# Pooled residual, layer norm, top-4-of-32 expert MLPs, final layer norm

A Trainium2 kernel in Tile, and a series of changes to it. Each change is traced through the code, then its result is given.

The prologue pools tokens over four window sizes, mixes and normalises them into `h`, and routes each token to 4 of 32 experts; `place` gives each token's slot in an expert and `gates` its weight. The main loop streams `w1` and `w2` through four `wpool` slots, computes each expert on 64 gathered slots, and keeps a pair's outputs in a `y` tile whose two planes hold interleaved column blocks. `combine` scatters finished pairs back into `acc` through `s`, the gated one-hot rows that `slot_rows` builds. For the last two pairs four PSUM banks `z` are seeded from `acc` by an identity matmul, and `onto` accumulates into them before `store` normalises and writes out; a conditional `overflow` pass serves experts with more than 64 tokens. The scheduler derives the waits from the recorded reads and writes of each tile, while `tc.issue_after` only fixes issue order on one engine.

## The inputs

The reference program's inputs, by name, type and shape:

~~~text
x: float32 [1, 256, 1024]
meta_tokens: float32 [16, 1024]
pool_w: float32 [1, 4, 256, 256]
pool_scale: float32 [1, 1024]
attn_w_in: float32 [0, 1024, 3088]
attn_b_f: float32 [0, 16]
attn_w_out: float32 [0, 1024, 1024]
ln_g: float32 [1, 2, 1024]
ln_b: float32 [1, 2, 1024]
router_w: float32 [1, 1024, 32]
router_b: float32 [1, 32]
w1: float32 [1, 32, 1024, 2048]
b1: float32 [1, 32, 2048]
w2: float32 [1, 32, 1024, 1024]
b2: float32 [1, 32, 1024]
~~~

## The kernel

This version passes the check below.

~~~python
from contextlib import ExitStack
import concourse.bass as bass
import concourse.tile as tile
from concourse import mybir
from concourse.bass import ds
from concourse.masks import make_identity
from concourse._compat import with_exitstack
F32 = mybir.dt.float32
BF16 = mybir.dt.bfloat16
I32 = mybir.dt.int32
U32 = mybir.dt.uint32
AF = mybir.ActivationFunctionType
ALU = mybir.AluOpType
AX = mybir.AxisListType
P = 128
D = 1024
SEQ = 256
NT = SEQ // P
N_META = 16
WINDOWS = (2, 4, 8, 16)
G = len(WINDOWS)
GD = D // G
E = 32
K = 4
CAP = 64
KC = D // P
LIMIT = 7.0
SWIGLU_ALPHA = 1.702
DN_ALPHA = 2.0 ** 0.25
EPS = 1e-5
W_BUFS = 4
WARM = 4
REST = 8
LEN = N_META + SEQ
AUX = 5 * KC + E + KC * E
@with_exitstack
def moe_trunk(ctx: ExitStack, tc: tile.TileContext, x, pool_w, aux_in, b1_in, w1, w2, w2_last, b2, out):
    nc = tc.nc
    const = ctx.enter_context(tc.tile_pool(name="const", bufs=1))
    small = ctx.enter_context(tc.tile_pool(name="small", bufs=2))
    mid = ctx.enter_context(tc.tile_pool(name="mid", bufs=2))
    wpool = ctx.enter_context(tc.tile_pool(name="wpool", bufs=W_BUFS))
    psum = ctx.enter_context(tc.tile_pool(name="psum", bufs=1, space=bass.MemoryType.PSUM))
    def bank(tag, bufs):
        return psum.tile([P, 512], F32, tag=tag, name=f"ps_{tag}", bufs=bufs)
    def bank_h():
        return bank("h", 2)
    turns = [0, 0]
    def bank_t(i=None):
        if i is None:
            i = turns[0] = 1 - turns[0]
        return bank(f"t{i}", 1)
    def bank_y():
        return bank("y", 1)
    def bank_o(i=None):
        if i is None:
            i = turns[1] = (turns[1] + 1) % 3
        return bank(f"o{i}", 1)
    ident = const.tile([P, P], F32, name="ident")
    make_identity(nc, ident)
    slots = const.tile([P, CAP], F32, name="slots")
    eids = const.tile([P, E], F32, name="eids")
    ones_f = const.tile([P, P], F32, name="ones_f")
    nc.vector.memset(ones_f, 1.0)
    eps_in = const.tile([P, 1], F32, name="eps_in")
    nc.vector.memset(eps_in, EPS / DN_ALPHA ** 2)
    eps_out = const.tile([P, 1], F32, name="eps_out")
    nc.vector.memset(eps_out, EPS)
    root = const.tile([P, 1], F32, name="root")
    ones_b = const.tile([P, P], BF16, name="ones_b")
    nc.vector.memset(ones_b, 1.0)
    before = const.tile([P, P], BF16, name="before")
    h = const.tile([P, NT, D], F32, name="h")
    b2r = const.tile([E + 1, D], F32, name="b2r")
    aux = const.tile([P, AUX], F32, name="aux")
    b1 = const.tile([P, 2 * KC * E], F32, name="b1")
    psT, g0T, b0T, g1T, b1nT = (aux[:, i * KC:(i + 1) * KC] for i in range(5))
    rb = aux[:, 5 * KC:5 * KC + E]
    rw = aux[:, 5 * KC + E:].rearrange("p (k e) -> p k e", e=E)
    b1T = b1.rearrange("p (c e u) -> p c e u", c=KC, u=2)
    gates = const.tile([P, NT, E], F32, name="gates")
    place = const.tile([P, NT, E], F32, name="place")
    over = const.tile([1, 1], I32, name="over")
    def spread(row, i, p):
        for k in range(4):
            spread.last = nc.tensor.matmul(p[:, k * P:(k + 1) * P], rhs=ident, start=True, stop=True,
                                           lhsT=row[:, 4 * i + k:4 * i + k + 1].to_broadcast([P, P]))
        return p
    def columns():
        return [mid.tile([P, KC // 2, 2 * CAP], F32, tag=f"xg{i}", name=f"xg{i}") for i in range(2)]
    def rstd(mv, eps):
        v = small.tile([P, NT], F32, name="ln_v")
        y = small.tile([P, NT], F32, name="ln_y")
        a = small.tile([P, NT], F32, name="ln_a")
        rstd.root = nc.scalar.activation(a, mv[:, :, 1], AF.Sqrt, bias=eps)
        nc.vector.tensor_scalar(v, mv[:, :, 1], eps, -0.5, op0=ALU.add, op1=ALU.mult)
        nc.vector.reciprocal(y, a)
        nc.vector.tensor_mul(a, y, y)
        nc.vector.tensor_mul(a, a, v)
        nc.vector.scalar_tensor_tensor(y, a, 1.5, y, op0=ALU.add, op1=ALU.mult)
        return y
    def dispatch(places, d):
        for t in range(NT):
            nc.vector.tensor_tensor(d[:, t], slots.unsqueeze(1).to_broadcast([P, 2, CAP]),
                                    places[:, t].unsqueeze(2).to_broadcast([P, 2, CAP]), op=ALU.is_equal)
    def gather(d, xg, banks):
        n = KC // len(banks)
        for b, bank_b in enumerate(banks):
            p = bank_b()
            for k in range(b * n, (b + 1) * n):
                for t in range(NT):
                    nc.tensor.matmul(p[:, (k % n) * P:(k % n + 1) * P], lhsT=h[:, t, k * P:(k + 1) * P],
                                     rhs=d[:, t].rearrange("p i s -> p (i s)"), start=(t == 0), stop=(t == NT - 1))
            for k in range(b * n, (b + 1) * n):
                pk = p[:, (k % n) * P:(k % n + 1) * P]
                if k < 4:
                    gx = nc.scalar.activation(xg[0][:, k, :], pk, AF.Identity, scale=g0T[:, k:k + 1],
                                              bias=b0T[:, k:k + 1])
                else:
                    nc.vector.tensor_scalar(xg[1][:, k - 4, :], pk, g0T[:, k:k + 1], b0T[:, k:k + 1],
                                            op0=ALU.mult, op1=ALU.add)
        return gx
    g1_b = const.tile([P, D], F32, name="g1_b")
    b1_b = const.tile([P, D], F32, name="b1_b")
    xg0 = columns()
    d0 = mid.tile([P, NT, 2, CAP], F32, tag="disp", name="d0")
    with tc.tile_pool(name="pro", bufs=1) as pro:
        xT = pro.tile([P, KC, LEN], F32, name="xT")
        zT = xT[:, :, N_META:]
        pw = pro.tile([P, G, 2, GD], F32, name="pw")
        xv = x.rearrange("p (k s) -> p k s", k=KC)
        pv = pool_w.rearrange("p (g c d) -> p g c d", g=G, c=2)
        nc.sync.dma_start(out=aux, in_=aux_in)
        for i in (1, 0):
            nc.sync.dma_start(out=xT[:, 4 * i:4 * i + 4], in_=xv[:, 4 * i:4 * i + 4])
            nc.sync.dma_start(out=pw[:, 2 * i:2 * i + 2], in_=pv[:, 2 * i:2 * i + 2])
        nc.sync.dma_start(out=b1, in_=b1_in)
        nc.scalar.dma_start(out=b2r, in_=b2)
        diff = pro.tile([P, P], F32, name="diff")
        nc.gpsimd.iota(diff, pattern=[[1, P]], base=0, channel_multiplier=-1, allow_small_or_imprecise_dtypes=True)
        nc.gpsimd.iota(slots, pattern=[[1, CAP]], base=0, channel_multiplier=0, allow_small_or_imprecise_dtypes=True)
        nc.gpsimd.iota(eids, pattern=[[1, E]], base=0, channel_multiplier=0, allow_small_or_imprecise_dtypes=True)
        nc.vector.tensor_scalar(before, diff, 0.0, None, op0=ALU.is_gt)
        def warm(n, p):
            for _ in range(n):
                w = nc.tensor.matmul(p, lhsT=ones_f, rhs=ones_f.unsqueeze(1).to_broadcast([P, 4, P]),
                                     start=True, stop=True)
            return w
        w = warm(WARM, bank_t())
        nc.scalar.activation(root, eps_in, AF.Sqrt)
        rg = pro.tile([P, KC, 2 * E], F32, name="rg")
        minus = pro.tile([P, P], F32, name="minus")
        nc.vector.memset(minus, -1.0)
        nc.vector.tensor_tensor(rg[:, :, :E], rw, g0T.unsqueeze(2).to_broadcast([P, KC, E]), op=ALU.mult)
        nc.vector.tensor_tensor(rg[:, :, E:], rw, b0T.unsqueeze(2).to_broadcast([P, KC, E]), op=ALU.mult)
        pc = bank_y()
        with tc.issue_after(w.ins):
            for k in range(KC):
                w = nc.tensor.matmul(pc[:, :2 * E], lhsT=minus, rhs=rg[:, k, :], start=(k == 0), stop=(k == KC - 1))
        with tc.issue_after(w.ins):
            warm(2, bank_t())
        cg = pro.tile([P, 2 * E], F32, name="cg")
        nc.scalar.copy(cg, pc[:, :2 * E])
        psc = pro.tile([P, KC], F32, name="psc")
        for g, wd in enumerate(WINDOWS):
            nc.scalar.mul(psc[:, 2 * g:2 * g + 2], psT[:, 2 * g:2 * g + 2], 1.0 / (wd * DN_ALPHA))
        uT = pro.tile([P, G, 2, SEQ], F32, name="uT")
        def pool(g):
            wd = WINDOWS[g]
            v = xT[:, 2 * g:2 * g + 2]
            n, s = 1, v
            while 2 * n < wd:
                s2 = pro.tile([P, 2, LEN], F32, tag=f"s{n % 3}", name="s2")
                nc.vector.tensor_tensor(s2[:, :, 2 * n - 1:], s[:, :, 2 * n - 1:], s[:, :, n - 1:LEN - n], op=ALU.add)
                s, n = s2, 2 * n
            o, lo = uT[:, g], N_META
            if wd == 2:
                nc.vector.tensor_tensor(o, v[:, :, lo - 1:LEN - 1], v[:, :, lo:], op=ALU.subtract)
            else:
                nc.vector.tensor_tensor(o, s[:, :, lo:], s[:, :, lo - n:LEN - n], op=ALU.add)
                nc.vector.scalar_tensor_tensor(o, v[:, :, lo:], -float(wd), o, op0=ALU.mult, op1=ALU.add)
        def mix(g, p):
            for c2 in range(2):
                for c in range(2):
                    nc.tensor.matmul(p[:, c2 * SEQ:(c2 + 1) * SEQ], lhsT=pw[:, g, c, c2 * P:(c2 + 1) * P],
                                     rhs=uT[:, g, c, :], start=(c == 0), stop=(c == 1))
        def sum_up(g, p):
            for c2 in range(2):
                k = 2 * g + c2
                nc.vector.scalar_tensor_tensor(zT[:, k], p[:, c2 * SEQ:(c2 + 1) * SEQ], psc[:, k:k + 1], zT[:, k],
                                               op0=ALU.mult, op1=ALU.add)
        pz = {g: b() for g, b in ((3, bank_h), (2, bank_h), (1, lambda: bank_o(2)), (0, bank_y))}
        for g in (3, 2, 1, 0):
            pool(g)
            mix(g, pz[g])
            if g == 1:
                sum_up(3, pz[3])
        for g in (2, 1, 0):
            sum_up(g, pz[g])
        nc.vector.tensor_sub(cg[:, E:], rb, cg[:, E:])
        zs = [[bank_t() for _ in range(NT)], [bank_o(t) for t in range(NT)]]
        mv = pro.tile([P, NT, 2], F32, name="mv")
        sts = [pro.tile([P, 2, 6], F32, name=f"st{t}") for t in range(NT)]
        def turn(i):
            for t in range(NT):
                for k in range(4):
                    nc.tensor.transpose(zs[i][t][:, k * P:(k + 1) * P], zT[:, 4 * i + k, t * P:(t + 1) * P], ident)
                nc.vector.bn_stats(sts[t][:, i, :], zs[i][t])
        turn(1)
        pls = [bank_h() for _ in range(NT)]
        for t in range(NT):
            for k in range(4, KC):
                nc.tensor.matmul(pls[t][:, :E], lhsT=zT[:, k, t * P:(t + 1) * P], rhs=rg[:, k, :E],
                                 start=(k == 4), stop=False)
        turn(0)
        for t in range(NT):
            for k in range(4):
                nc.tensor.matmul(pls[t][:, :E], lhsT=zT[:, k, t * P:(t + 1) * P], rhs=rg[:, k, :E],
                                 start=False, stop=(k == 3))
        for t in range(NT):
            nc.vector.bn_aggr(mv[:, t, :], sts[t])
        rs = rstd(mv, eps_in)
        nmr = pro.tile([P, NT], F32, name="nmr")
        nc.vector.scalar_tensor_tensor(nmr, mv[:, :, 0], -1.0, rs, op0=ALU.mult, op1=ALU.mult)
        logits = pro.tile([P, NT, E], F32, name="logits")
        top_v = pro.tile([P, NT, 8], F32, name="top_v")
        top_i = pro.tile([P, NT, 8], U32, name="top_i")
        top_f = pro.tile([P, NT, 8], F32, name="top_f")
        neg = pro.tile([P, NT], F32, name="neg")
        ex = pro.tile([P, NT, K], F32, name="ex")
        exs = pro.tile([P, NT], F32, name="exs")
        eq = pro.tile([P, NT, K, E], F32, name="eq")
        mask = pro.tile([P, NT, E], F32, name="mask")
        mask_b = pro.tile([P, NT, E], BF16, name="mask_b")
        for t in range(NT):
            nc.vector.scalar_tensor_tensor(logits[:, t, :], cg[:, :E], mv[:, t, 0:1], pls[t][:, :E],
                                           op0=ALU.mult, op1=ALU.add)
            nc.vector.scalar_tensor_tensor(logits[:, t, :], logits[:, t, :], rs[:, t:t + 1], cg[:, E:],
                                           op0=ALU.mult, op1=ALU.add)
        for i in range(2):
            for t in range(NT):
                nc.scalar.activation(h[:, t, i * 512:(i + 1) * 512], zs[i][t], AF.Identity,
                                     scale=rs[:, t:t + 1], bias=nmr[:, t:t + 1])
        def last_row(row, dst):
            for i in range(2):
                nc.scalar.copy(dst[:, i * 512:(i + 1) * 512], spread(row, i, bank_y()))
        last_row(g1T, g1_b)
        with tc.issue_after(spread.last.ins):
            warm(1, bank_o(2))
        for t in range(NT):
            nc.vector.max(top_v[:, t, :], logits[:, t, :])
            nc.vector.max_index(top_i[:, t, :], top_v[:, t, :], logits[:, t, :])
        nc.vector.tensor_copy(top_f, top_i)
        for t in range(NT):
            nc.vector.tensor_tensor(eq[:, t], eids.unsqueeze(1).to_broadcast([P, K, E]),
                                    top_f[:, t, :K].unsqueeze(2).to_broadcast([P, K, E]), op=ALU.is_equal)
            nc.vector.tensor_reduce(mask[:, t, :], eq[:, t].rearrange("p k e -> p e k"), axis=AX.X, op=ALU.add)
        nc.vector.tensor_copy(mask_b, mask)
        pp = bank_o(2)
        nc.tensor.matmul(pp[:, 0:E], lhsT=before, rhs=mask_b[:, 0, :], start=True, stop=True)
        nc.tensor.matmul(pp[:, E:2 * E], lhsT=before, rhs=mask_b[:, 1, :], start=True, stop=False)
        nc.tensor.matmul(pp[:, E:2 * E], lhsT=ones_b, rhs=mask_b[:, 0, :], start=False, stop=True)
        nc.tensor.matmul(pp[0:1, 2 * E:3 * E], lhsT=ones_b[:, 0:1], rhs=mask_b[:, 0, :], start=True, stop=False)
        nc.tensor.matmul(pp[0:1, 2 * E:3 * E], lhsT=ones_b[:, 0:1], rhs=mask_b[:, 1, :], start=False, stop=True)
        nc.vector.scalar_tensor_tensor(place, pp[:, :2 * E].rearrange("p (t e) -> p t e", t=NT), 1.0, mask,
                                       op0=ALU.add, op1=ALU.mult)
        nc.vector.tensor_scalar_add(place, place, -1.0)
        dispatch(place[:, :, 0:2], d0)
        gx = gather(d0, xg0, (bank_t, bank_t, bank_o, bank_o))
        nc.vector.tensor_scalar_mul(neg, top_v[:, :, 0], -1.0)
        with tc.issue_after(gx.ins):
            for t in range(NT):
                nc.scalar.activation(ex[:, t, :], top_v[:, t, :K], AF.Exp, bias=neg[:, t:t + 1],
                                     accum_out=exs[:, t:t + 1])
        nc.vector.reciprocal(exs, exs)
        for t in range(NT):
            nc.vector.tensor_scalar_mul(ex[:, t, :], ex[:, t, :], exs[:, t:t + 1])
            nc.vector.tensor_mul(eq[:, t], eq[:, t], ex[:, t, :].unsqueeze(2).to_broadcast([P, K, E]))
            nc.vector.tensor_reduce(gates[:, t, :], eq[:, t].rearrange("p k e -> p e k"), axis=AX.X, op=ALU.add)
        most = small.tile([1, 1], F32, name="most")
        nc.vector.tensor_reduce(most, pp[0:1, 2 * E:3 * E], axis=AX.X, op=ALU.max)
        nc.vector.tensor_copy(over, most)
    work = ctx.enter_context(tc.tile_pool(name="work", bufs=1))
    acc = work.tile([P, NT, D], F32, name="acc")
    def load_w1(src, pieces=((0, 4), (0, 4))):
        v = src.rearrange("(i p j) f -> i p j f", p=P, j=4)
        ts = []
        for i, js in enumerate(pieces):
            wt = wpool.tile([P, 4, 2 * D], F32, tag="w", name="w1t")
            for j, j2 in zip(js, js[1:]):
                nc.sync.dma_start(out=wt[:, j:j2], in_=v[i][:, j:j2])
            ts.append(wt)
        return lambda k: ts[k // 4][:, k % 4, :]
    def load_w2(src, js=(0, KC)):
        v = src.rearrange("(p j) f -> p j f", j=KC)
        wt = wpool.tile([P, KC, D], F32, tag="w", name="w2t")
        for j, j2 in zip(js, js[1:]):
            nc.sync.dma_start(out=wt[:, j:j2], in_=v[:, j:j2])
        return lambda k: wt[:, k, :].rearrange("p (c o s) -> p o c s", c=2, o=2)
    def load_w2_halves():
        ts = wpool.tile([P, 2, KC, 512], F32, tag="w", name="w2h")
        for c, pieces in enumerate(((0, 4, 8), (0, 4, 6, 8))):
            for k, k2 in zip(pieces, pieces[1:]):
                nc.sync.dma_start(out=ts[:, c, k:k2], in_=w2_last[c, :, k:k2])
        return [ts[:, c] for c in range(2)]
    def dispatched(places):
        d = mid.tile([P, NT, 2, CAP], F32, tag="disp", name="disp")
        dispatch(places, d)
        return d
    def slot_rows(d, gate):
        dg = work.tile([P, NT, 2, CAP], F32, tag="dg", name="dg", bufs=1)
        nc.vector.tensor_mul(dg, d, gate.unsqueeze(3).to_broadcast([P, NT, 2, CAP]))
        s = work.tile([P, 2, SEQ], F32, tag="srow", name="srow", bufs=2)
        p = bank_t()
        for t in range(NT):
            nc.tensor.transpose(p[:, t * P:(t + 1) * P], dg[:, t].rearrange("p i s -> p (i s)"), ident)
        nc.scalar.copy(s[:, 0], p[:, :SEQ])
        nc.scalar.copy(s[:CAP, 1], p[CAP:, :SEQ])
        nc.scalar.copy(s[CAP:, 1], p[:CAP, :SEQ])
        return s
    def mlp_in(xcols, w1k):
        ph = [bank_h() for _ in range(2)]
        for k in range(KC):
            wk = w1k(k)
            for u in range(2):
                for hf in range(2):
                    last[k // 4] = nc.tensor.matmul(ph[u][hf * CAP:(hf + 1) * CAP], lhsT=xcols(k),
                                                    rhs=wk[:, u * D + hf * 512:u * D + (hf + 1) * 512],
                                                    start=(k == 0), stop=(k == KC - 1))
        return ph
    def swiglu(ph, bias, banks=(bank_t, bank_t)):
        pre = []
        for u in range(2):
            hs = work.tile([P, 512], F32, tag="hs", name="hs", bufs=3)
            nc.scalar.copy(hs, ph[u])
            pt = banks[u]()
            for j in range(4):
                nc.tensor.transpose(pt[:, j * P:(j + 1) * P], hs[:, j * P:(j + 1) * P], ident)
            a = work.tile([P, KC, CAP], F32, tag=f"a{u}", name=f"a{u}", bufs=1)
            nc.vector.tensor_add(a, pt.rearrange("p (c s) -> p c s", s=CAP),
                                 bias[:, :, u].unsqueeze(2).to_broadcast([P, KC, CAP]))
            pre.append(a)
        gate, up = pre
        nc.vector.tensor_scalar_min(gate, gate, LIMIT)
        sig = work.tile([P, KC, CAP], F32, tag="sig", name="sig", bufs=1)
        nc.scalar.activation(sig, gate, AF.Sigmoid, scale=SWIGLU_ALPHA)
        nc.vector.tensor_scalar(up, up, LIMIT, -LIMIT, op0=ALU.min, op1=ALU.max)
        nc.vector.tensor_mul(gate, gate, sig)
        act = work.tile([P, KC, CAP], F32, tag="act", name="act", bufs=2)
        nc.vector.scalar_tensor_tensor(act.rearrange("p c s -> p (c s)"), up.rearrange("p c s -> p (c s)"), 1.0,
                                       gate.rearrange("p c s -> p (c s)"), op0=ALU.add, op1=ALU.mult)
        return act
    def rows_of(o, i):
        r = (o ^ i) * CAP
        return slice(r, r + CAP)
    def out_evac(py, y, cols, i):
        for o in range(2):
            r = rows_of(o, i)
            if o:
                nc.scalar.copy(y[r, o, cols], py[o])
            else:
                nc.vector.tensor_copy(y[r, o, cols], py[o])
    def mlp_out(act, w2k, y, i, to=bank_y):
        p = to()
        py = [p[rows_of(o, i)] for o in range(2)]
        for n in range(KC):
            hf, j = divmod(n, 4)
            wk = w2k(n)
            for o in range(2):
                nc.tensor.matmul(py[o], lhsT=act[:, 2 * j + hf, :], rhs=wk[:, o],
                                 start=(n == 0), stop=(n == KC - 1))
        out_evac(py, y, slice(0, 512), i)
    def mlp_out_half(py, act, wt, ks):
        for n in ks:
            hf, j = divmod(n, 4)
            for o in range(2):
                w = nc.tensor.matmul(py[o], lhsT=act[:, 2 * j + hf, :], rhs=wt[:, n, o * 256:(o + 1) * 256],
                                     start=(n == 0), stop=(n == KC - 1))
        return w
    def outputs():
        return work.tile([P, 2, 512], F32, tag="y", name="y", bufs=2)
    def combine(y, s, first=False):
        for t in range(NT):
            for o in range(2):
                p = bank_o()
                nc.tensor.matmul(p, lhsT=s[:, o, t * P:(t + 1) * P], rhs=y[:, o, :], start=True, stop=True)
                a = acc[:, t, :].rearrange("p (c o s) -> p o c s", c=2, o=2)[:, o]
                pv = p.rearrange("p (c s) -> p c s", c=2)
                if first:
                    nc.vector.tensor_copy(a, pv)
                else:
                    nc.vector.tensor_add(a, a, pv)
    def add_rest():
        for i in range(2):
            sl = slice(i * 512, (i + 1) * 512)
            p = spread(g0T, i, bank_o())
            for t in range(NT):
                r = work.tile([P, 512], F32, tag="hs", name="rest", bufs=3)
                nc.vector.tensor_mul(r, h[:, t, sl], p)
                nc.vector.scalar_tensor_tensor(acc[:, t, sl], r, DN_ALPHA, acc[:, t, sl], op0=ALU.mult, op1=ALU.add)
        p = bank_o()
        for t in range(NT):
            nc.tensor.transpose(p[:E, t * P:(t + 1) * P], gates[:, t, :], ident)
        gT = work.tile([E + 1, SEQ], F32, name="gT")
        nc.vector.memset(gT[E:E + 1, :], DN_ALPHA)
        nc.scalar.copy(gT[:E], p[:E, :SEQ])
        for t in range(NT):
            for i in range(2):
                p = bank_o()
                sl = slice(i * 512, (i + 1) * 512)
                nc.tensor.matmul(p, lhsT=gT[:, t * P:(t + 1) * P], rhs=b2r[:, sl], start=True, stop=True)
                nc.vector.tensor_add(acc[:, t, sl], acc[:, t, sl], p)
    def store(z, sts):
        mv, os = small.tile([P, NT, 2], F32, name="ln_mv"), []
        for t in range(NT):
            nc.vector.bn_aggr(mv[:, t, :], sts[t])
            os.append([o.rearrange("p k s -> p (k s)") for o in columns()])
        rs = rstd(mv, eps_out)
        def apart(v):
            return v.rearrange("p (c s) -> p c s", c=2)
        for t in range(NT):
            for o in range(2):
                nc.vector.scalar_tensor_tensor(apart(os[t][o]), z[t][o], mv[:, t, 0:1], by_tile(g1_b)[:, o],
                                               op0=ALU.subtract, op1=ALU.mult)
        for t in range(NT):
            for o in range(2):
                nc.vector.scalar_tensor_tensor(apart(os[t][o]), apart(os[t][o]), rs[:, t:t + 1], by_tile(b1_b)[:, o],
                                               op0=ALU.mult, op1=ALU.add)
                nc.sync.dma_start(out=out[t * P:(t + 1) * P, o * 512:(o + 1) * 512], in_=os[t][o])
    def overflow():
        with tc.For_i(0, E, 1) as e:
            pe = work.tile([P, NT, 2], F32, tag="pe", name="pe", bufs=2)
            ge = work.tile([P, NT, 2], F32, tag="ge", name="ge", bufs=2)
            be = work.tile([P, KC, 1, 2], F32, tag="be", name="be", bufs=2)
            nc.vector.tensor_copy(pe[:, :, 0:1], place[:, :, ds(e, 1)])
            nc.vector.tensor_scalar_add(pe[:, :, 1:2], place[:, :, ds(e, 1)], -float(CAP))
            for i in range(2):
                nc.vector.tensor_copy(ge[:, :, i:i + 1], gates[:, :, ds(e, 1)])
            nc.vector.tensor_copy(be, b1T[:, :, ds(e, 1), :])
            w1k = load_w1(w1[ds(e, 1)].rearrange("e d f -> (e d) f"))
            w2k = load_w2(w2[ds(e, 1)].rearrange("e d f -> (e d) f"))
            for c in range(1, SEQ // CAP, 2):
                nc.vector.tensor_scalar_add(pe, pe, -float(CAP if c == 1 else 2 * CAP))
                d = dispatched(pe)
                xg = columns()
                gather(d, xg, (bank_o, bank_o))
                s = slot_rows(d, ge)
                y = outputs()
                for i in range(2):
                    ph = mlp_in(lambda k: xg[k // 4][:, k % 4, i * CAP:(i + 1) * CAP], w1k)
                    mlp_out(swiglu(ph, be[:, :, 0, :]), w2k, y, i)
                combine(y, s)
    pairs, acts, w2s, last = {}, {}, {}, [None, None]
    def prepare(pair):
        d = dispatched(place[:, :, 2 * pair:2 * pair + 2])
        s = slot_rows(d, gates[:, :, 2 * pair:2 * pair + 2])
        xg = columns()
        gather(d, xg, (bank_o, bank_o))
        pairs[pair] = s, outputs(), xg
    def finish(e, to=bank_y):
        pair, i = divmod(e, 2)
        mlp_out(acts[e], w2s[e], pairs[pair][1], i, to)
    pairs[0] = None, None, xg0
    z = []
    def by_tile(v):
        return v.rearrange("p (c o s) -> p o c s", c=2, o=2)
    def onto(y, s, cols, i=None, last=False):
        for t in range(NT):
            for o in range(2):
                r, v = (slice(0, P), o) if i is None else (rows_of(o, 0), o ^ i)
                w = nc.tensor.matmul(z[t][o][:, cols], lhsT=s[r, v, t * P:(t + 1) * P], rhs=y[r, o, cols],
                                     start=False, stop=last, skip_group_check=True)
        return w
    for e in range(E):
        pair, i = divmod(e, 2)
        w1k = load_w1(w1[e], ((0, 4), (0, 4) if e < E - 1 else (0, 2, 3, 4)))
        for x in range(max(e - 1, 0), e + (e == E - 3)):
            if e <= E - 3:
                w2s[x] = load_w2(w2[x])
        if i == 0:
            xg = pairs[pair][-1]
        ph = mlp_in(lambda k: xg[k // 4][:, k % 4, i * CAP:(i + 1) * CAP], w1k)
        if e == 0:
            with tc.issue_after(last[1].ins):
                pairs[0] = slot_rows(d0, gates[:, :, 0:2]), outputs(), xg0
        elif e <= E - 3:
            if i and pair:
                s, y, _ = pairs[pair - 1]
                with tc.issue_after(last[0].ins):
                    combine(y, s, pair == 1)
            finish(e - 1)
        acts[e] = swiglu(ph, b1T[:, :, e, :], (bank_t, bank_t) if e < E - 2 else (lambda: bank_t(0), bank_y))
        if e == E - 1:
            nc.scalar.activation(root, acts[e][:, 0, 0:1], AF.Sqrt, scale=0.0, bias=eps_out)
        if i and e + 1 < E:
            prepare(pair + 1)
        if e == REST:
            with tc.issue_after(last[1].ins):
                add_rest()
        if e == REST + 4:
            with tc.issue_after(last[1].ins):
                last_row(b1nT, b1_b)
        if e == E - 3:
            finish(e, lambda: bank_t(0))
            s, y, _ = pairs[pair]
            z += [[bank_o(), bank_o()], [bank_o(), bank_t(1)]]
            for t in range(NT):
                for o in range(2):
                    nc.tensor.matmul(z[t][o], lhsT=ident, rhs=by_tile(acc[:, t])[:, o], start=True, stop=False,
                                     skip_group_check=True)
            onto(y, s, slice(0, 512))
    s, y, _ = pairs[E // 2 - 1]
    mlp_out(acts[E - 2], load_w2(w2[E - 2], (0, 2, 4, 6, 8)), y, 0, bank_h)
    wts = load_w2_halves()
    y1 = outputs()
    sts = [small.tile([P, 4, 6], F32, name="ln_st") for _ in range(NT)]
    pys = []
    for c in range(2):
        p = (bank_h, bank_y)[c]()
        pys.append([p[rows_of(o, 0), :256] for o in range(2)])
    def close(c):
        cols = slice(c * 256, (c + 1) * 256)
        out_evac(pys[c], y1, cols, 0)
        w = onto(y1, s, cols, 1, c == 1)
        for t in range(NT):
            for o in range(2):
                nc.vector.bn_stats(sts[t][:, 2 * c + o, :], z[t][o][:, cols])
        return w
    w = mlp_out_half(pys[0], acts[E - 1], wts[0], range(KC))
    with tc.issue_after(w.ins):
        w = onto(y, s, slice(0, 512), 0)
    with tc.issue_after(w.ins):
        w = mlp_out_half(pys[1], acts[E - 1], wts[1], range(4))
    with tc.issue_after(w.ins):
        w = close(0)
    with tc.issue_after(w.ins):
        mlp_out_half(pys[1], acts[E - 1], wts[1], range(4, KC))
    close(1)
    store([[z[t][o].rearrange("p (c s) -> p c s", c=2) for o in range(2)] for t in range(NT)], sts)
    with tc.issue_after(rstd.root.ins):
        for t in range(NT):
            for o in range(2):
                nc.scalar.copy(by_tile(acc[:, t])[:, o], z[t][o].rearrange("p (c s) -> p c s", c=2))
    n_over = nc.values_load(over[0:1, 0:1], min_val=0, max_val=SEQ)
    with tc.If(n_over > CAP):
        overflow()
        sts = [small.tile([P, 2, 6], F32, name="ln_st2") for _ in range(NT)]
        for t in range(NT):
            for i in range(2):
                nc.vector.bn_stats(sts[t][:, i, :], acc[:, t, i * 512:(i + 1) * 512])
        store([[by_tile(acc[:, t])[:, o] for o in range(2)] for t in range(NT)], sts)
def kernel(**inputs):
    import numpy as np
    import concourse.bacc as bacc
    from concourse.bass_utils import run_bass_kernel_spmd
    f = {n: np.asarray(a) for n, a in inputs.items()}
    pw = f["pool_w"].reshape(G, 2, P, GD).transpose(2, 0, 1, 3).reshape(P, -1)
    b1t = f["b1"].reshape(E, 2, 2, 4, P).transpose(4, 3, 2, 0, 1).reshape(P, -1)
    aux = [f["pool_scale"].reshape(KC, P).T, f["ln_g"].reshape(2, KC, P)[0].T, f["ln_b"].reshape(2, KC, P)[0].T,
           f["ln_g"].reshape(2, KC, P)[1].T, f["ln_b"].reshape(2, KC, P)[1].T,
           np.broadcast_to(f["router_b"].reshape(1, E), (P, E)),
           f["router_w"].reshape(KC, P, E).transpose(1, 0, 2).reshape(P, -1)]
    x = np.concatenate([f["meta_tokens"], f["x"].reshape(SEQ, D)])
    laid = {
        "x": x.T.reshape(KC, P, LEN).transpose(1, 0, 2).reshape(P, -1),
        "pool_w": pw,
        "aux": np.concatenate(aux, axis=1),
        "b1": b1t,
        "w1": f["w1"].reshape(E, KC // 4, 4, P, 2 * D).transpose(0, 1, 3, 2, 4).reshape(E, D, 2 * D),
        "w2": f["w2"].reshape(E, KC, P, D).transpose(0, 2, 1, 3).reshape(E, D, D),
        "w2_last": f["w2"].reshape(E, KC, P, 2, 512)[-1].transpose(2, 1, 0, 3),
        "b2": np.concatenate([f["b2"].reshape(E, D), f["ln_b"].reshape(2, D)[:1]]),
    }
    nc = bacc.Bacc("TRN2", target_bir_lowering=False, num_devices=1)
    arrays, args = {}, []
    for name, a in laid.items():
        a = np.ascontiguousarray(a)
        arrays[f"in_{name}"] = a
        args.append(nc.dram_tensor(f"in_{name}", a.shape, mybir.dt.from_np(a.dtype), kind="ExternalInput").ap())
    args.append(nc.dram_tensor("out", (SEQ, D), F32, kind="ExternalOutput").ap())
    with tile.TileContext(nc) as tc:
        moe_trunk(tc, *args)
    r = run_bass_kernel_spmd(nc, [arrays], core_ids=[0])
    return r.results[0]["out"].reshape(SEQ, 2, 2, 256).transpose(0, 2, 1, 3).reshape(1, SEQ, D)
~~~

## The check

Each version is built for the chip and then run in the instruction-level simulator with its race detector on. The run must end, and the outputs must be finite and agree with the reference within bounds. A version can fail by a data race (a PSUM bank conflict among them), a semaphore race, a deadlock, NaN or inf, wrong values, a read of memory that it has not written, or a refusal by the build. The simulator fills memory that was never written with NaN and refuses most reads of bytes that still belong to an earlier tile. Tile gives a tile its slot at its first write; tiles of one tag take their slots in the order in which the code first writes them, while other ready work may be reordered; a deadlock over slots is found when the kernel is built.

## Change 1, to the kernel above

~~~diff
--- before.py
+++ after.py
@@ -526,9 +526,8 @@
             for o in range(2):
                 nc.vector.bn_stats(sts[t][:, 2 * c + o, :], z[t][o][:, cols])
         return w
-    w = mlp_out_half(pys[0], acts[E - 1], wts[0], range(KC))
-    with tc.issue_after(w.ins):
-        w = onto(y, s, slice(0, 512), 0)
+    mlp_out_half(pys[0], acts[E - 1], wts[0], range(KC))
+    w = onto(y, s, slice(0, 512), 0)
     with tc.issue_after(w.ins):
         w = mlp_out_half(pys[1], acts[E - 1], wts[1], range(4))
     with tc.issue_after(w.ins):
~~~

The change drops the `tc.issue_after(w.ins)` that queued `onto(y, s, slice(0, 512), 0)` behind the `pys[0]` matmuls, leaving the two calls in code order only. Two things are to be checked: whether every matmul into `z[t][o]` still follows the `start=True` matmul on `ident`, and whether that `onto` call still reads `y` only after `mlp_out(acts[E - 2], ...)` has evacuated its rows.

At `e == E - 3` a matmul with `lhsT=ident` and `start=True` fills all 512 columns of each `z[t][o]`. The call that lost its block comes later in the code and writes the same four tiles with `start=False`. The block only queued TensorE instructions behind a `pys[0]` matmul, which writes another bank. The write-after-write edges on `z[t][o]` come from the recorded accesses of that tile, so the seed stays ahead; the Trainium skill, page "TensorE: Matmul & The Clock Gate", states that matmuls start and complete in program order. For `i` 0 and 1 alike the rows are `rows_of(o, 0)`, so each bank sees one 64-row tile.

`mlp_out(acts[E - 2], ...)` ends in `out_evac` with `i` 0, which writes `y[0:64, 0]` on VectorE and `y[64:128, 1]` on ScalarE, 512 columns each. `onto` with `i` 0 reads exactly these rows, against `s[0:64, 0]` and `s[64:128, 1]`. Each read overlaps a recorded write, so it waits for that copy. Moving ahead of the `pys[0]` matmuls changes no operand, since those read `acts[E - 1]` and `wts[0]`.

Verdict: it passes the check.

Result: the version passed the check.

## Change 2, on top of change 1

~~~diff
--- before.py
+++ after.py
@@ -512,16 +512,15 @@
     s, y, _ = pairs[E // 2 - 1]
     mlp_out(acts[E - 2], load_w2(w2[E - 2], (0, 2, 4, 6, 8)), y, 0, bank_h)
     wts = load_w2_halves()
-    y1 = outputs()
     sts = [small.tile([P, 4, 6], F32, name="ln_st") for _ in range(NT)]
     pys = []
     for c in range(2):
         p = (bank_h, bank_y)[c]()
-        pys.append([p[rows_of(o, 0), :256] for o in range(2)])
+        pys.append([p[rows_of(o, 1), :256] for o in range(2)])
     def close(c):
         cols = slice(c * 256, (c + 1) * 256)
-        out_evac(pys[c], y1, cols, 0)
-        w = onto(y1, s, cols, 1, c == 1)
+        out_evac(pys[c], y, cols, 1)
+        w = onto(y, s, cols, 1, c == 1)
         for t in range(NT):
             for o in range(2):
                 nc.vector.bn_stats(sts[t][:, 2 * c + o, :], z[t][o][:, cols])
~~~

The change removes `y1`, so the last expert's results go through `pys` at `rows_of(o, 1)` into the other rows of `y`, which `close` then passes to `onto`. Two things are to be checked: whether `out_evac` leaves the rows of `y` that expert `E - 2` filled untouched, and whether `onto` with `i` equal to 1 reads the rows of `y` that `out_evac` wrote.

`rows_of(o, i)` starts at `(o ^ i) * CAP`. `mlp_out(acts[E - 2], ...)` with `i` 0 therefore filled `y[0:64, 0]` and `y[64:128, 1]`. `out_evac(pys[c], y, cols, 1)` writes `y[64:128, 0, cols]` and `y[0:64, 1, cols]`. The four blocks are disjoint, so the rows of expert `E - 2` stay as they were.

`onto` with `i` 1 does not use `rows_of(o, 1)`. Its line is `(rows_of(o, 0), o ^ i)`: for `o` 0 it takes `y[0:64, 0, cols]` with `s[0:64, 1]`, and for `o` 1 it takes `y[64:128, 1, cols]` with `s[64:128, 0]`. Those rows of `y` belong to expert `E - 2`. In `slot_rows`, `s[:CAP, 1]` comes from `p[CAP:, :SEQ]` and `s[CAP:, 0]` is that same half, so these rows of `s` belong to expert `E - 1`.

Every token in one of the 64 slots of expert `E - 1` thus receives, under that expert's gate, the output of expert `E - 2` in the same slot. The blocks `y[64:128, 0]` and `y[0:64, 1]`, which hold the true results, are read by no matmul. All bytes read are written and finite, so the outcome is wrong values.

Verdict: it gives wrong values.

Result: the version gave wrong values.

~~~text
output 0 (1, 256, 1024): relative error 6.318e-02 (under 2e-2 is asked for); farthest at (0, 10, 30): 1.731119155883789 for 0.5782994627952576
~~~

## Change 3, on top of change 1

~~~diff
--- before.py
+++ after.py
@@ -505,10 +505,11 @@
             s, y, _ = pairs[pair]
             z += [[bank_o(), bank_o()], [bank_o(), bank_t(1)]]
             for t in range(NT):
-                for o in range(2):
-                    nc.tensor.matmul(z[t][o], lhsT=ident, rhs=by_tile(acc[:, t])[:, o], start=True, stop=False,
+                for c in range(2):
+                    nc.tensor.matmul(z[t][c], lhsT=ident, rhs=acc[:, t, c * 512:(c + 1) * 512], start=True, stop=False,
                                      skip_group_check=True)
-            onto(y, s, slice(0, 512))
+            for c in range(2):
+                onto(y, s, c)
     s, y, _ = pairs[E // 2 - 1]
     mlp_out(acts[E - 2], load_w2(w2[E - 2], (0, 2, 4, 6, 8)), y, 0, bank_h)
     wts = load_w2_halves()
~~~

The change seeds each `z[t][c]` from a contiguous 512-column half of `acc` instead of a `by_tile` view, and calls `onto(y, s, c)` once per half. Two things are to be checked: whether `onto`, given `c` as `cols`, adds both planes of `y` to all the intended columns of `z`, and whether the later readers of `z` in `close` and `store` assume the column order now seeded.

`onto` is declared `def onto(y, s, cols, i=None, last=False)`, so `onto(y, s, c)` sets `cols` to the integer 0, then 1. The first matmul, with `t` and `o` both 0, writes `z[0][0][:, 0]` and reads `y[0:128, 0, 0]`. An integer index removes its axis, where `slice(0, 512)` kept it: the output pattern steps over 128 partitions and has no free dimension. The Trainium skill, page "SBUF — State Buffer", states that dim 0 alone gives an operand's partitions and that every later dim is an element step. The matmul is left with no column dimension, and the build refuses its output.

`store` pairs `z[t][o]` with `by_tile(g1_b)[:, o]`, so column 256 of `z[t][0]` stands for output column 512. The new seed takes `acc[:, t, c * 512:(c + 1) * 512]`, which puts output column 256 there. `onto` also sends plane `o` of `y` to `z[t][o]`, not to a half `c`. This column order is a second fault, but it lies in values, which exist only once the kernel is built, so the refusal is met first.

Verdict: the build refuses it.

Result: the version was refused by the build.

~~~text
AssertionError: ap=AP(tensor=PSumTensorHandle(name='ps_o0_3716', shape=VecI64([128, 512]), dtype=dt.float32, base_partition=0, manual_sbuf_range=None, manual_base_name=None, donated_from=None), offset=0, ap=[[512, 128]], const_val=None, runtime_checks=(), dep_tracking_offset=None)
  line 581, in kernel: with tile.TileContext(nc) as tc:
~~~

## Change 4, on top of change 1

~~~diff
--- before.py
+++ after.py
@@ -467,8 +467,8 @@
     def onto(y, s, cols, i=None, last=False):
         for t in range(NT):
             for o in range(2):
-                r, v = (slice(0, P), o) if i is None else (rows_of(o, 0), o ^ i)
-                w = nc.tensor.matmul(z[t][o][:, cols], lhsT=s[r, v, t * P:(t + 1) * P], rhs=y[r, o, cols],
+                r = slice(0, P) if i is None else rows_of(o, i)
+                w = nc.tensor.matmul(z[t][o][:, cols], lhsT=s[r, o, t * P:(t + 1) * P], rhs=y[r, o, cols],
                                      start=False, stop=last, skip_group_check=True)
         return w
     for e in range(E):
@@ -517,11 +517,11 @@
     pys = []
     for c in range(2):
         p = (bank_h, bank_y)[c]()
-        pys.append([p[rows_of(o, 0), :256] for o in range(2)])
+        pys.append([p[rows_of(o, 1), :256] for o in range(2)])
     def close(c):
         cols = slice(c * 256, (c + 1) * 256)
-        out_evac(pys[c], y1, cols, 0)
-        w = onto(y1, s, cols, 1, c == 1)
+        out_evac(pys[c], y, cols, 1)
+        w = onto(y, s, cols, 1, c == 1)
         for t in range(NT):
             for o in range(2):
                 nc.vector.bn_stats(sts[t][:, 2 * c + o, :], z[t][o][:, cols])
~~~

The change makes `onto` take `rows_of(o, i)` with plane `o` of `s`, and sends the last expert's results into `y` at those rows, leaving `y1` allocated but unused. Two things are to be checked: whether the rows of `s` and `y` that `onto` pairs belong to the same expert for each `i`, and whether the never-written `y1` leaves the slots of tag `y` available.

`slot_rows` gives plane 0 of `s` the pair's even expert in rows 0-63 and the odd one in rows 64-127, and swaps them in plane 1. For `i` 0 `onto` takes `s[0:64, 0]` and `s[64:128, 1]`, both even, with the rows of `y` that `mlp_out(acts[E - 2], ...)` evacuated. For `i` 1 it takes `s[64:128, 0]` and `s[0:64, 1]`, both odd, with the rows that `out_evac(pys[c], y, cols, 1)` writes. The pairing holds. `y1` has no first write, so it takes neither of the two slots of tag `y`.

The bank remains. `z[1][1]`, the last bank that `onto` writes, receives a matmul on rows 64-127 for `i` 0 and, in `close(0)`, one on rows 0-63, each writing 128 partitions. The Trainium skill, page "PSUM — Partial Sum Buffer", states that different row tiles cannot access one bank at once and that software must synchronise them. `close(0)` waits for its evacuations, which wait for the `pys[0]` matmuls, placed in the code before that `onto`. The `issue_after` blocks behind `w`, and the write-after-write edge between two matmuls of the same engine, give issue order without a semaphore. Two row tiles write one bank unordered, a data race.

Verdict: it fails with a data race.

Result: the version failed with a data race.

~~~text
PsumBankConflict: PSUM bank conflict (core 0): PE WRITE(ps_t1_3719) and the earlier PE WRITE(ps_t1_3719) both use PSUM bank 0, partitions 0-31, and nothing orders them: the earlier instruction is PE instruction #2251 and engine PE is only synchronized with PE instructions through #2250. PSUM collision: two Tensor Engine matmuls from different row tiles (stationary operands at SBUF partitions 64 and 0, tiling mode 64x128) write the same PSUM bank quadrant (partitions 0-127 and 0-127) without ordering. The PE array runs different row tiles of one tiling mode concurrently; on trn2 this is NRT error 1004 (PSUM_COLLISION) at 4 or more fp32 columns per matmul and silently wrong sums at 1-2 columns. Order the two with a semaphore wait, or put them on different banks. (neuron-cc's scheduler fences such pairs, in a pass concourse does not run; Tile serializes the accesses to each PSUM bank.)
[cut]
~~~
